# Modulated transformer block with gated attention branches and a feed-forward network

A Trainium2 kernel in Tile, and a series of changes to it. Each change is traced through the code, then its result is given.

The kernel modulates normalised activations, runs windowed attention and two gated branches, projects the result and applies a feed-forward network over two halves of 512 tokens. Each operand of the large products is split into a high and a low float32r tile, and three TensorE products per block accumulate in PSUM banks of the tags `mm` and `at`. The gate of feature blocks 2 to 7 uses seven block products per feature block (`GSTEP`), whose operand sums are made by `block_sums`, `gate_sums` and `gate_prep_b` and whose results are combined by `gate_evict`. Tagged pools supply the weights (`raw`, `wh`, `wl`), the streams (`hs`, `xs`) and the larger tiles (`mid`, `j`, `h`). The framework orders reads and writes of each tile, and while `in_order[0]` is set the engine calls also keep their program order.

## The inputs

The reference program's inputs, by name, type and shape:

~~~text
x: float32 [1, 1024, 1024]
c: float32 [1, 1024]
w_ada: float32 [1, 1024, 6144]
b_ada: float32 [1, 6144]
norm1_g: float32 [1, 1024]
w_in: float32 [1, 1024, 3840]
gm_v_g: float32 [1, 512]
gm_w_s: float32 [1, 8, 128, 128]
gm_b_s: float32 [1, 8, 128]
q_norm_g: float32 [1, 64]
k_norm_g: float32 [1, 64]
attn_sink: float32 [1, 8]
w_a: float32 [1, 512, 1024]
w_b: float32 [1, 512, 1024]
w_o: float32 [1, 1024, 1024]
norm2_g: float32 [1, 1024]
w_ffn_in: float32 [1, 1024, 5632]
w_ffn_out: float32 [1, 2816, 1024]
~~~

## The kernel

This version passes the check below. Parts that the changes do not touch are left out, as marked.

~~~python
from contextlib import ExitStack
import concourse.bass as bass
import concourse.tile as tile
from concourse import mybir
from concourse.masks import make_identity
from concourse._compat import with_exitstack
F32 = mybir.dt.float32
F32R = mybir.dt.float32r
BF16 = mybir.dt.bfloat16
AF = mybir.ActivationFunctionType
ALU = mybir.AluOpType
AX = mybir.AxisListType
PSUM = bass.MemoryType.PSUM
P = 128
D = 1024
S = 1024
KT = D // P
HALF = 512
NT = HALF // P
NB = S // P
GW = 512
GROUPS = 8
HD = 64
NH = 8
NKV = 2
QPK = NH // NKV
DFF = 2816
NF = DFF // P
EPS = 1e-6
NEG = -1e30
UNIT = 1024
FA, FB, FC = 2, 1, 4
# ... lines 33 to 56 left out
):
# ... lines 58 to 60 left out
        def __init__(self, eng):
            self.eng = eng
        def __getattr__(self, name):
            f = getattr(self.eng, name)
            def call(*args, **kw):
                ins = f(*args, **kw)
                if in_order[0]:
                    tc.keep_in_program_order(ins)
                return ins
            return call
    V, A, G, T = (Engine(e) for e in (nc.vector, nc.scalar, nc.gpsimd, nc.tensor))
    pool = lambda name, bufs=1, **kw: tc.tile_pool(name=name, bufs=bufs, **kw)
# ... lines 73 to 78 left out
    dram = ctx.enter_context(tc.tile_pool(name="dram", bufs=1, space=bass.MemoryType.DRAM))
# ... lines 80 to 83 left out
    def nm(s):
        n_names[0] += 1
        return f"{s}_{n_names[0]}"
    def mm_bank():
        return psum.tile([P, 512], F32, tag="mm", name=nm("mm"))
    def at_bank():
        return psum.tile([P, 512], F32, tag="at", name=nm("at"))
    def tmp(dt=F32):
        return t2.tile([P, 512], dt, tag="t2", name=nm("t2"))
    def stream(tag):
        return t2.tile([P, 512], F32, tag=tag, name=nm(tag), bufs=2)
    def midt(dt, shape):
        return mid.tile([P, 2048], dt, tag="mid", name=nm("mid")).rearrange(
            "p (a b) -> p a b", a=shape
        )
    def hid():
        return hpool.tile([P, 2048], F32R, tag="h", name=nm("h")).rearrange(
            "p (a b) -> p a b", a=4
        )
    jpools = []
    def jt(dt, shape):
        return jpools[0].tile([P, 2048], dt, tag="j", name=nm("j")).rearrange(
            "p (a b) -> p a b", a=shape
        )
    def sm(n, name):
        return small.tile([P, n], F32, tag=name, name=nm(name))
    def load(dst, src):
        tc.keep_in_program_order(nc.sync.dma_start(dst, src))
    def store(dst, src):
        nc.gpsimd.dma_start(dst, src)
    def after(ins, prev):
        if prev is not None:
            tc.add_manual_dep(
# ... lines 117 to 120 left out
    def raw_unit(src):
        r = wpool.tile([P, UNIT], F32, tag="raw", name=nm("raw"))
        load(r, src)
        return r
    def unit(src, eng=None, raw=None):
        r = raw if raw is not None else raw_unit(src)
        h = wpool.tile([P, UNIT], F32R, tag="wh", name=nm("wh"))
        l = wpool.tile([P, UNIT], F32R, tag="wl", name=nm("wl"))
# ... lines 129 to 131 left out
    def mm3(out, a, b, first, last):
        T.matmul(out, a[0], b[0], start=first, stop=False)
        T.matmul(out, a[0], b[1], start=False, stop=False)
        T.matmul(out, a[1], b[0], start=False, stop=last)
    ident = const.tile([P, P], F32, tag="ident", name="ident")
    make_identity(nc, ident)
    identr = const.tile([P, P], F32R, tag="identr", name="identr")
    V.tensor_copy(identr, ident)
    ones = const.tile([P, P], F32, tag="ones", name="ones")
    V.memset(ones, 1.0)
    zeros = const.tile([P, P], F32R, tag="zeros", name="zeros")
    V.tensor_scalar(zeros, ones, 0.0, None, op0=ALU.mult)
    nhalf = const.tile([P, 16], F32, tag="nhalf", name="nhalf")
    V.memset(nhalf, -0.5)
    epsc = const.tile([P, 1], F32, tag="epsc", name="epsc")
    V.memset(epsc, EPS)
    cc = const.tile([P, 72], F32, tag="cc", name="cc")
    bada, g1c, g2c, bsT = cc[:, :48], cc[:, 48:56], cc[:, 56:64], cc[:, 64:72]
    badap = const.tile([P, 48], F32, tag="badap", name="badap")
    def load_cond():
        crow = wpool.tile([P, UNIT], F32, tag="raw", name="crow")[0:1, :]
        load(crow, c.unsqueeze(0))
        load(cc, cols)
        return crow
    def silu_rows(crow):
        pcs = [at_bank() for _ in range(2)]
        for i, pc in enumerate(pcs):
            T.matmul(pc, ones[0:1, :], crow[:, i * 512 : (i + 1) * 512], start=True, stop=True)
        return pcs
    def silu_cond(pcs):
        for i, pc in enumerate(pcs):
            A.activation(silu_c[:, i * 512 : (i + 1) * 512], pc, AF.Silu)
    mod = const.tile([P, 48], F32, tag="mod", name="mod")
    acc_mod = const.tile([P, 48], F32, tag="acc_mod", name="acc_mod")
    SH1, SC1, GT1, SH2, SC2, GT2 = (8 * i for i in range(6))
    def ada_dot(r, col):
        V.scalar_tensor_tensor(
            out=r, in0=r, scalar=1.0, in1=silu_c, op0=ALU.mult, op1=ALU.mult,
            accum_out=acc_mod[:, col : col + 1],
        )
# ... lines 172 to 181 left out
    def ada_pair(k):
        r = midt(F32, 2)
        load(r.rearrange("p a b -> p (a b)"), w_ada1[k])
        return r
    x1d = dram.tile([D, S], F32, tag="x1d", name="x1d")
    NP = NF // 2
    wS = dram.tile([NP, P, 4 * HALF], F32, tag="wS", name="wS")
    tA = dram.tile([NP, P, 4 * HALF], F32, tag="tA", name="tA")
    tB = dram.tile([NP, P, 4 * HALF], F32, tag="tB", name="tB")
    rows_d = lambda n, name, w=HALF: dram.tile([n, P, w], F32, tag=name, name=name)
# ... lines 192 to 196 left out
    silu_c = cpool.tile([P, D], F32, tag="c", name="silu_c")
    rows = apool.tile([P, GW + 2 * HD + NH], F32, tag="rows", name="rows")
    vgain, gq, gk = rows[:, :GW], rows[:, GW : GW + HD], rows[:, GW + HD : GW + 2 * HD]
    sinkb = rows[:, GW + 2 * HD :]
    gqk = apool.tile([P, HD], F32, tag="gqk", name="gqk")
    nsink = apool.tile([P, NH], F32, tag="nsink", name="nsink")
    bias = apool.tile([P, NH, 384], BF16, tag="bias", name="bias")
    def attention_constants():
        load(rows, rowv.partition_broadcast(P))
        tc.keep_in_program_order(V.scalar_tensor_tensor(
            out=gqk, in0=gq, scalar=HD ** -0.5, in1=gk, op0=ALU.mult, op1=ALU.mult))
        V.tensor_scalar(nsink, sinkb, -1.0, None, op0=ALU.mult)
# ... lines 209 to 216 left out
    def build_bias(d0, d1, heads):
        for h in heads:
            V.scalar_tensor_tensor(
                out=bias[:, h, :], in0=d0, scalar=-(2.0 ** -(h + 1)), in1=d1, op0=ALU.mult,
                op1=ALU.add,
            )
    kbuf = apool.tile([P, 2, NKV, 5 * P], F32R, tag="kbuf", name="kbuf")
    def open_bank(bank, one, zero):
        T.matmul(bank, zero, one.unsqueeze(1).to_broadcast([P, 4, P]), start=True, stop=False)
    def rstd(sums, n, r):
        ms = sm(5, "ms")
        V.tensor_scalar(ms[:, :n], sums, 1.0 / D, EPS, op0=ALU.mult, op1=ALU.add)
        G.tensor_tensor(r[:, :n], ms[:, :n], nhalf[:, :n], op=ALU.pow)
    def col_rstd(ss, n, r):
        pt = at_bank()
        for i in range(n):
            T.matmul(pt[:, i : i + 1], ss[:, i * P : (i + 1) * P], ones[:, 0:1], start=True, stop=True)
        rstd(pt[:, :n], n, r)
    def spread(r, n):
        bc = at_bank()
        for i in range(n):
            T.matmul(bc[:, i * P : (i + 1) * P], r[:, i : i + 1].to_broadcast([P, P]), ident,
                     start=True, stop=True)
        return bc[:, : n * P]
    def ss_tile():
        return small.tile([P, 640], F32, tag="ss", name=nm("ss"), bufs=1)
    rcol = [const.tile([P, 5], F32, tag=f"rcol{i}", name=f"rcol{i}") for i in range(4)]
# ... lines 244 to 257 left out
    def split(src, dh, dl, eng=None):
        A.copy(dh, src)
        (eng or V).tensor_tensor(dl, src, dh.bitcast(F32), op=ALU.subtract)
# ... lines 261 to 276 left out
    def v_tile(ps):
        vt = attp.tile([P, 2, P], F32R, tag="vt", name=nm("vt"), bufs=5)
        for h in range(NKV):
            split(ps[:, h * HD : (h + 1) * HD], vt[:, h, h * HD : (h + 1) * HD],
                  vt[:, h, (1 - h) * HD : (2 - h) * HD])
        return vt
# ... lines 283 to 309 left out
    def q_mult(q, r):
        q3 = q.rearrange("p (h d) -> p h d", d=HD)
        V.tensor_tensor(q3, q3, r.unsqueeze(2).to_broadcast([P, NH, HD]), op=ALU.mult)
    def q_split(q):
        q3 = q.rearrange("p (h d) -> p h d", d=HD)
        out = []
        for g in range(2):
            qg = q3[:, g * 4 : g * 4 + 4, :]
            qhl = attp.tile([P, 512], F32R, tag="pt", name=nm("qhl"), bufs=6)
# ... lines 319 to 329 left out
    def window(b, koff):
        lo = max(b - 1, 0)
        hi = min(b + 1, NB - 1)
        return lo - koff, hi - lo + 1, (lo - b + 1) * P
    act = [None]
    def scores(b, koff, kv, qs):
# ... lines 336 to 340 left out
        for j in range(QPK):
# ... lines 342 to 345 left out
            lb = attp.tile([P, 384], F32, tag="lb", name=nm("lb"), bufs=8)[:, :n]
# ... lines 347 to 360 left out
    def normalise(lbs, es, den):
        V.tensor_tensor(den, den, es, op=ALU.add)
        V.reciprocal(den, den)
        for j in range(QPK):
            V.tensor_scalar(lbs[j], lbs[j], den[:, j : j + 1], None, op0=ALU.mult)
    def transposed(lbs):
        pts = []
        for c in range(0, lbs[0].shape[-1], P):
# ... lines 369 to 371 left out
            pH = attp.tile([P, 512], F32R, tag="pt", name=nm("pH"), bufs=6)
            pL = attp.tile([P, 512], F32R, tag="pt", name=nm("pL"), bufs=6)
# ... lines 374 to 391 left out
    EARLY = 6
    Q = HALF
    firsts, raw2 = {}, []
    def first_unit(i):
        r = raw_unit(w_gate[EARLY - 2 + i])
        h, l = (firsts[p][:, i * UNIT : (i + 1) * UNIT] for p in range(2))
        A.copy(h, r)
        V.tensor_tensor(l, r, h.bitcast(F32), op=ALU.subtract)
        return h, l
# ... lines 401 to 414 left out
    def ada_load():
        if ada_queue:
            col, gain = ada_queue.pop(0)
            ada_ahead.append((col, gain, raw_unit(w_ada2[col - GT1])))
    def ada_next(more=True):
        if not ada_ahead:
            return
        col, gain, r = ada_ahead.pop(0)
        ada_dot(r, col)
        ada_end(col, gain)
        if more:
            ada_load()
    ada_halves = []
    def ada_half_load(tag="hs"):
        if ada_queue:
            col, gain = ada_queue.pop(0)
            t = [stream(tag) for _ in range(2)]
            for i in range(2):
                load(t[i], w_ada2[col - GT1][:, i * 512 : (i + 1) * 512])
            ada_halves.append((col, gain, t))
    def ada_pair_load():
        i = ada_queue[0][0] - GT1
        t = midt(F32, 2)
        store(t, w_ada2[i : i + 2].rearrange("a p b -> p a b"))
        for j in range(2):
            col, gain = ada_queue.pop(0)
            ada_ahead.append((col, gain, t[:, j, :]))
    def ada_half(more=None):
        if not ada_halves:
            return
        col, gain, t = ada_halves.pop(0)
        part = sm(16, "part")[:, :1]
        for i, acc_col in enumerate((acc_mod[:, col : col + 1], part)):
            V.scalar_tensor_tensor(out=t[i], in0=t[i], scalar=1.0,
                                   in1=silu_c[:, i * 512 : (i + 1) * 512], op0=ALU.mult,
                                   op1=ALU.mult, accum_out=acc_col)
        added(acc_mod[:, col : col + 1], part)
        ada_end(col, gain)
        if more:
            ada_half_load(more)
    def x_rows(hf, k):
        return xT[k * P : (k + 1) * P, hf * HALF : (hf + 1) * HALF]
    def flat(t):
        return t.rearrange("p a b -> p (a b)")
    def added(dst, src):
        V.tensor_tensor(dst, dst, src, op=ALU.add)
    next_x = {}
    def x_square(i):
        if i == 0:
            next_x["ms"] = sm(8, "xms")
        t, c = i // 2, i % 2
        xk = stream("hs")
        load(xk, xr[t * P : (t + 1) * P, c * 512 : (c + 1) * 512])
        A.activation(xk, xk, AF.Square, accum_out=next_x["ms"][:, i : i + 1])
    def x_rstd():
        m = next_x["ms"].rearrange("p (t c) -> p t c", c=2)
        s = sm(4, "xs4")
        V.tensor_tensor(s, m[:, :, 0], m[:, :, 1], op=ALU.add)
        rstd(s, NT, rcol[1])
    dsh = const.tile([P, 16], F32, tag="dsh", name="dsh")[:, :4]
    blk = {}
    chunk = {}
    def block_load(k, name):
        if k < 4:
            chunk[name] = stream("hs" if name[0] == "a" else "xs")
            store(chunk[name], (x0d if name[0] == "a" else x1sd)[4 * int(name[1]) + k])
    def block_part(name, k, src, kind, bias=None):
        if k == 0:
            blk[name] = (kind(), kind())
        h, l = (x[:, k, :] for x in blk[name])
        if bias is None:
            A.copy(h, src)
            return lambda: V.tensor_tensor(l, src, h.bitcast(F32), op=ALU.subtract)
        A.activation(h, src, AF.Identity, bias=bias)
        return lambda: V.scalar_tensor_tensor(out=l, in0=src, scalar=bias, in1=h.bitcast(F32),
                                              op0=ALU.add, op1=ALU.subtract)
    def block_sums(k, part, kinds):
        c = slice(k, k + 1)
        a0, a1, b0, b1 = (chunk[x] for x in ("a0", "a1", "b0", "b1"))
        b11 = lambda: block_part("B11", k, a0, kinds[0], mod[:, SH1 + k : SH1 + k + 1])
        b21 = lambda: block_part("B21", k, a1, kinds[0], mod[:, SH1 + 4 + k : SH1 + 5 + k])
        t2 = lambda: block_part("T2", k, b1, kinds[1], mod[:, SH1 + 4 + k : SH1 + 5 + k])
        if k == 3 and part == 0:
            low = b11()
            V.tensor_tensor(b1, b1, b0, op=ALU.subtract)
            low1 = block_part("T3", k, b1, kinds[1], dsh[:, c])
            low()
            low2 = b21()
            low1()
            low2()
            for x in blk["B22"]:
                A.activation(x[:, k, :], x[:, k, :].bitcast(F32), AF.Copy, scale=-1.0)
            return
        if k == 3:
            V.tensor_tensor(b0, b0, a0, op=ALU.subtract)
            added(b1, a0)
            low = t2()
            V.tensor_tensor(a1, b1, a1, op=ALU.subtract)
            low1 = block_part("T4", k, a1, kinds[2])
            low()
            low = block_part("T1", k, b0, kinds[1])
            low1()
            low()
            return
        if part == 0:
            if k == 0:
                V.tensor_tensor(dsh, mod[:, SH1 + 4 : SH1 + 8], mod[:, SH1 : SH1 + 4], op=ALU.subtract)
            V.tensor_tensor(b1, b1, b0, op=ALU.subtract)
            low3 = block_part("T3", k, b1, kinds[1], dsh[:, c])
            V.tensor_tensor(b0, b0, a0, op=ALU.subtract)
            low1 = block_part("T1", k, b0, kinds[1])
            low3()
            added(b1, a0)
            low2 = t2()
            low1()
            low2()
            block_load(k + 1, "b0")
            for x in blk["B22"]:
                A.activation(x[:, k, :], x[:, k, :].bitcast(F32), AF.Copy, scale=-1.0)
            return
        low, low1 = b11(), b21()
        low()
        low1()
        block_load(k + 1, "a0")
        V.tensor_tensor(a1, b1, a1, op=ALU.subtract)
        low = block_part("T4", k, a1, kinds[2])
        block_load(k + 1, "b1")
        low()
        block_load(k + 1, "a1")
    raws, gunits, acc, held = {}, {}, {}, []
    def gate_load(d):
        raws[d] = raw_unit(w_ga[d]), raw_unit(w_gb[d])
    def gate_prep_a(d):
        gunits[d] = [unit(None, V, raws[d][0])]
    def gate_sums(d):
        r, b = raws[d]
        s1 = tmp()
        V.tensor_tensor(s1, b[:, :Q], b[:, Q:], op=ALU.add)
        added(b[:, :Q], r[:, :Q])
        raws[d] = r, b, s1
    def begin_split(src, n=UNIT):
        h, l = (wpool.tile([P, UNIT], F32R, tag=x, name=nm(x)) for x in ("wh", "wl"))
        A.copy(h, src)
        return (h, l), lambda: V.tensor_tensor(l, src, h.bitcast(F32), op=ALU.subtract)
    def gate_prep_b(d):
        w, low = begin_split(raws[d][1])
        h, l, s1 = tmp(F32R), tmp(F32R), raws[d][2]
        A.copy(h, s1)
        gunits[d] += [w, None, (h, l)]
        def rest():
            r = raws[d][0]
            added(r[:, :Q], s1)
            added(r[:, Q:], r[:, :Q])
            V.tensor_tensor(l, s1, h.bitcast(F32), op=ALU.subtract)
        return low, rest
    def gate_prep_c(d):
        gunits[d][2], low = begin_split(raws.pop(d)[0])
        return low
    GSTEP = ((0, 0, "B11", 0), (1, 0, "T3", 1), (0, 1, "B21", 0), (2, 0, "T2", 2),
             (1, 1, "T4", 1), (3, 0, "T1", 2), (2, 1, "B22", 2))
    def gate_step(d, i):
        u, part, name, b = GSTEP[i]
        first = i in (0, 1, 3)
        if first:
            acc[d, b] = at_bank() if b == 2 else mm_bank()
        w, t, bank = gunits[d][u], blk[name], acc[d, b]
        for k in range(4):
            ks = slice(part * Q + k * P, part * Q + (k + 1) * P)
            for j, (p, q) in enumerate(((0, 0), (0, 1), (1, 0))):
                T.matmul(bank, w[p][:, ks], t[q][:, k, :], start=first and k + j == 0,
                         stop=k == 3 and j == 2, skip_group_check=True)
    gate_t, base_t, branch_t = {}, {}, {}
    def gate_evict(d, i):
        bank, g, c = acc[d, GSTEP[i][3]], gate_t.get(d), base_t.get(d)
        if i == 0:
            base_t[d] = stream("xs")
            A.copy(base_t[d], bank)
            gate_t[d] = midt(F32, 4)
        elif i == 2:
            A.activation(g[:, 0, :], bank, AF.Tanh, scale=0.5)
        else:
            o = g[:, (3, None, 1, 1, 3, 2)[i - 1], :]
            x, op = (bank, ALU.add) if i in (1, 4) else (o if i == 5 else c, ALU.subtract)
            V.tensor_tensor(o, x, (o if i == 4 else c) if x is bank else bank, op=op)
            if i > 3:
                A.activation(o, o, AF.Tanh, scale=0.5 if i == 6 else -0.5)
    def branch_load(d):
        branch_t[d] = midt(F32, 4)
        store(flat(branch_t[d]), pd[d])
    def gating(d, hf=None, out=None):
        g, b = gate_t[d], branch_t[d]
        cs = slice(0, 4) if hf is None else slice(2 * hf, 2 * hf + 2)
        V.scalar_tensor_tensor(out=g[:, cs, :], in0=g[:, cs, :], scalar=1.0, in1=b[:, cs, :],
                               op0=ALU.add, op1=ALU.mult)
        for h in range(2) if hf is None else (hf,):
            o = g[:, 2 * h, :] if out is None or h else out
            V.tensor_tensor(o, g[:, 2 * h, :], g[:, 2 * h + 1, :], op=ALU.add)
            if out is None or h:
                store(md[h][d], o)
    def half(hf):
        base = hf * NT
        koff = 0 if hf == 0 else NT - 1
        if hf == 0:
# ... lines 618 to 646 left out
            root = sm(5, "ms")
            A.activation(root, total[:, : NT + 1], AF.Sqrt, scale=1.0 / D, bias=epsc)
            ada_dot(r[:, 0, :], SC1)
            ada_end(SC1, g1c[:, 0:1])
            ada_dot(r[:, 1, :], SH1)
            V.reciprocal(rcol[0], root)
            wq = unit(None, V, wq0)
            wk = [wpool.tile([P, UNIT], F32R, tag=x, name=nm(x)) for x in ("wh", "wl")]
# ... lines 655 to 673 left out
        for k in range(KT):
            if hf == 0:
                x = xt[k]
                h4 = hl4[:, k, :]
                sh = mod[:, SH1 + k : SH1 + k + 1]
                if 0 < k < KT - 1:
                    r = ada_pair(k + 1)
                V.scalar_tensor_tensor(out=x, in0=x, scalar=mod[:, SC1 + k : SC1 + k + 1], in1=rb,
                                       op0=ALU.mult, op1=ALU.mult)
                ada_end(SH1 + k)
                A.activation(hH[k // 4][:, k % 4, :], x[:, :HALF], AF.Identity, bias=sh)
                if k == 0:
# ... lines 686 to 746 left out
        for b in range(3):
            w = 512 if hf == 0 and b < 2 else 256
            r = attp.tile([P, 512], F32, tag="pt", name=nm("kraw"), bufs=6)
# ... lines 750 to 765 left out
        def prepare(eng=G):
            if srcs:
                units.append(unit(srcs.pop(0), eng))
        def begin_unit():
            r = raw_unit(srcs.pop(0))
            h, l = (wpool.tile([P, UNIT], F32R, tag=x, name=nm(x)) for x in ("wh", "wl"))
# ... lines 772 to 774 left out
        def prepare_due():
            for _ in range(due[0]):
                prepare()
            due[0] = 0
        def gate_part(wg, pg, ks):
            for k in ks:
                kc = slice(k * P, (k + 1) * P)
                mm3(pg, (wg[0][:, kc], wg[1][:, kc]),
                    (hH[k // 4][:, k % 4, :], hL[k // 4][:, k % 4, :]), k == 0, k == KT - 1)
        def gate(wg):
            pg = mm_bank()
            gate_part(wg, pg, range(KT))
            return pg
# ... lines 788 to 809 left out
        def fill(n):
            for _ in range(n):
                if fillers:
                    f = fillers.pop(0)
                    f[0](*f[1:])
        if hf == 0:
            def x_spread():
                bc = spread(rcol[1], NT)
                next_x["rb"] = ss_tile()[:, :HALF]
                A.copy(next_x["rb"], bc)
            xks = {}
            def x_load(k):
                xks[k] = stream(("hs", "xs")[k % 2])
                load(xks[k], xT[k * P : (k + 1) * P, HALF:])
            def x_mod(k):
# ... lines 825 to 829 left out
                if k < KT:
                    xk = xks[k]
                    V.scalar_tensor_tensor(out=xk, in0=xk, scalar=mod[:, SC1 + k : SC1 + k + 1],
                                           in1=next_x["rb"], op0=ALU.mult, op1=ALU.mult)
                    store(x1sd[k], xk)
                    A.activation(h_next[0][k // 4][:, k % 4, :], xk, AF.Identity,
                                 bias=mod[:, SH1 + k : SH1 + k + 1])
                if k:
                    x_low(k - 1)
            def x_low(k):
                hi, lo = (t[k // 4][:, k % 4, :] for t in h_next)
                V.scalar_tensor_tensor(out=lo, in0=xks.pop(k),
                                       scalar=mod[:, SH1 + k : SH1 + k + 1],
                                       in1=hi.bitcast(F32), op0=ALU.add, op1=ALU.subtract)
        vps = [mm_bank() for _ in range(NT)]
# ... lines 845 to 855 left out
        kdt = mid.tile([P, 2048], F32, tag="mid", name=nm("kd")).rearrange(
# ... lines 857 to 876 left out
        def q_step(s):
            i, kv = work[s]
            return scores(base + i, koff, kv, qs[i // 2][:, (i % 2) * 8 : (i % 2) * 8 + 8, :])
# ... lines 880 to 904 left out
        for s in range(nw):
            if s:
                prepare_due()
                sc = q_step(s)
                pts = transposed(st)
                den = exps(*sc, work[s][1])
            fill(FA)
            if hf == 0 and 0 < s < 7:
                x_square(s + 1)
            if hf == 0 and s == 7:
                x_rstd()
            if hf == 1 and 0 < s < 6:
                ada_half("hs" if s < 5 else None)
            elif hf == 1 and s == 0:
                ada_half_load()
            normalise(sc[0], sc[2], den)
            if s == 0:
                end_unit()
            st = sc[0]
            if s == nw - 1:
                for vg in vgs:
                    act[0] = after(A.activation(vg, vg, AF.Gelu_apprx_tanh), act[0])
                for t, vg in enumerate(vgs[:3]):
                    V.tensor_tensor_reduce(
                        out=stream("hs"), in0=vg, in1=vg, op0=ALU.mult, op1=ALU.add,
                        scale=1.0, scalar=0.0, accum_out=vr[:, t : t + 1])
            if s:
                i, kv = work[s - 1]
                values(base + i, koff, kv, pts, vts, i, oH, oL)
            if s == nw - 1:
                A.activation(stream("hs"), vgs[3], AF.Square, accum_out=vr[:, 3:])
                for vg in vgs[:2]:
                    V.tensor_tensor(vg, vg, vgain, op=ALU.mult)
# ... lines 938 to 945 left out
        for t, vg in enumerate(vgs):
            cs = slice(t * HD, (t + 1) * HD)
            v3 = vg.rearrange("p (g d) -> p g d", d=HD)
            A.activation(vH[:, :, cs], v3, AF.Identity, scale=vr[:, t : t + 1])
            V.scalar_tensor_tensor(
                out=vL[:, :, cs], in0=v3, scalar=vr[:, t : t + 1], in1=vH[:, :, cs].bitcast(F32),
# ... lines 952 to 974 left out
        def gate_act(pg):
            sg = tmp()
            A.activation(sg, pg, AF.Tanh, scale=0.5)
            return sg
        sgs = [gate_act(pg) for pg in gates0]
# ... lines 980 to 993 left out
            x_load(0)
            x_load(1)
            jobs.extend((k, lambda k=k: x_mod(k)) for k in range(KT))
            jobs.append((7, lambda: x_mod(KT)))
        else:
            apool_ctx.close()
            jpools.append(ffn_ctx.enter_context(pool("j", 6, reuse_waits="tile")))
            kinds = (lambda: midt(F32R, 4)), (lambda: jt(F32R, 4)), hid
            blk["B22"] = (hH[1], hL[1])
            for x in ("b0", "a0", "b1", "a1"):
                block_load(0, x)
            jobs.extend((2 * k + p, lambda k=k, p=p: block_sums(k, p, kinds))
                        for k in range(4) for p in range(2))
        for d in range(KT):
            in_order[0] = d < 2
            if 0 < d < KT - 1:
                wab.append(unit(None, V, abr.pop(0)))
                if d + 2 + hf < KT:
                    abr.append(raw_unit(w_ab[d + 2 + hf]))
            elif d:
                if hf == 0:
                    early.append(unit(None, V, early_raw[0]))
                else:
                    gate_sums(2)
                    for low in gate_prep_b(2):
                        low()
            if hf and d == 5:
                gate_load(2)
            if hf and d == 6:
                gate_prep_a(2)
# ... lines 1024 to 1043 left out
            if d < 2:
                V.tensor_tensor(ms[0], ms[0], ms[1], op=ALU.add)
                store(md[hf][d], ms[0])
            in_order[0] = False
            while jobs and jobs[0][0] <= d:
                jobs.pop(0)[1]()
            if hf == 0:
                ada_next(d < 4)
                if d > 5:
                    early_raw.append(raw_unit((w_q[0], w_kv[0])[d - 6]))
# ... lines 1054 to 1057 left out
    def held_projection():
        w, t = held.pop()
        pb = at_bank()
        for k in range(4):
            kc = slice(k * P, (k + 1) * P)
            mm3(pb, (w[0][:, kc], w[1][:, kc]), (t[0][:, k, :], t[1][:, k, :]), k == 0, k == 3)
        c = tmp()
        A.copy(c, pb)
        nc.scalar.dma_start(pd[KT - 1][:, 2 * Q : 3 * Q], c)
    m0 = []
    def m_tiles(kind):
        return [(kind(F32R, 4), kind(F32R, 4)) for _ in range(2)]
    m_src = {}
    def m_load(m, hf, k, t=None):
        m_src[k] = t = stream("hs") if t is None else t
        store(t, md[hf][k])
    def m_split(m, k):
        h, l = (x[:, k % 4, :] for x in m[k // 4])
        split(m_src.pop(k), h, l)
    ada_half_load()
    for d in range(2, KT):
        last = d == KT - 1
        in_order[0] = True
        if d == 2:
            gate_step(d, 0)
            gate_evict(d, 0)
            gate_step(d, 1)
            held_projection()
            low_c = gate_prep_c(d)
            gate_evict(d, 1)
            low_c()
            gate_load(d + 1)
            gate_step(d, 2)
            gate_evict(d, 2)
            branch_load(d)
            branch_load(d + 1)
            gate_step(d, 3)
            gate_evict(d, 3)
            gate_prep_a(d + 1)
            gate_step(d, 4)
            gate_evict(d, 4)
            gate_sums(d + 1)
            low_b, low_s = gate_prep_b(d + 1)
            gate_step(d, 5)
            gate_evict(d, 5)
            low_b()
            low_s()
            ada_half("hs")
            continue
        gate_step(d, 0)
        gate_evict(d, 0)
        gate_step(d - 1, 6)
        low_c = gate_prep_c(d)
        gate_evict(d - 1, 6)
        low_c()
        if not last:
            gate_load(d + 1)
        gate_step(d, 1)
        gate_evict(d, 1)
        gate_step(d, 2)
        gate_evict(d, 2)
        if d > 2:
            if last:
# ... lines 1121 to 1127 left out
        if not last:
            branch_load(d + 1)
            ada_half("hs")
        gate_step(d, 3)
        gate_evict(d, 3)
        if not last:
            gate_prep_a(d + 1)
        else:
            wo_next = unit(w_o[0], V)
            for k in (0, 1):
                m_split(m0, k)
                m_load(m0, 0, k + 2)
        gate_step(d, 4)
        gate_evict(d, 4)
        if not last:
            gate_sums(d + 1)
            low_b, low_s = gate_prep_b(d + 1)
        else:
            m_split(m0, 6)
            for k in (2, 3):
                m_split(m0, k)
                m_load(m0, 0, k + 2)
            m_src[7] = tmp()
            gating(d, 0, m_src[7])
        gate_step(d, 5)
        gate_evict(d, 5)
        if not last:
            low_b()
            if d in (3, 4, 5):
                ada_half("hs")
            low_s()
            ada_half("hs" if d < KT - 2 else None)
    in_order[0] = False
    for k in (4, 5, 7):
        m_split(m0, k)
    gate_step(KT - 1, 6)
    gate_evict(KT - 1, 6)
    gating(KT - 1, 1)
    m = m0
    for hf in range(2):
        if hf == 1:
            h2[0] = [[hid(), hid()], [hid(), hid()]]
            x1B.extend([midt(F32, 4), midt(F32, 4)])
            h2m.extend([midt(F32, 4), midt(F32, 4)])
            for part in range(2):
                firsts[part] = flat(jt(F32R, 4))
        ss = ss_tile()[:, :HALF]
        def mod2(d):
            xk = stream("hs")
            load(xk, x1d[d * P : (d + 1) * P, :HALF])
            hi, lo = (t[d // 4][:, d % 4, :] for t in h2[0])
            modulate(xk, rb, d, SC2, SH2, hi, lo, h2m[d // 4][:, d % 4, :])
        for d in range(KT):
            wo = wo_next
            if d < KT - 1:
                wo_next = unit(w_o[d + 1])
            elif hf == 0:
                wo_next = unit(w_o[0])
            else:
                raw1 = raw_unit(w_gate[1])
                raw2.append(raw_unit(w_gate[2]))
            if hf == 1 and d == 6:
                early.append(unit(w_gate[0], V))
            in_order[0] = hf == 1 and d > 5
            if hf == 1 and d in (2, 4):
                early.append(first_unit(d // 2 - 1))
            xk = stream("xs")
            load(xk, x_rows(hf, d))
            pw = mm_bank()
            for k in range(KT):
                if hf == 1 and (d, k) == (2, 0):
                    col_rstd(sums[0], NT, rcol[2])
                if hf == 1 and (d, k) == (3, 3):
                    rb = spread(rcol[2], NT)
                kc = slice(k * P, (k + 1) * P)
                mm3(pw, (wo[0][:, kc], wo[1][:, kc]),
                    (m[k // 4][0][:, k % 4, :], m[k // 4][1][:, k % 4, :]), k == 0, k == KT - 1)
            if hf == 1:
                if d < 2:
                    ada_half(None if d else "hs")
                for i in {3: (0, 1), 4: (2,), 5: (3, 4), 6: (5,), 7: (6,)}.get(d, ()):
                    mod2(i)
            x1 = tmp() if hf == 0 else x1B[d // 4][:, d % 4, :]
            V.scalar_tensor_tensor(out=x1, in0=pw, scalar=mod[:, GT1 + d : GT1 + d + 1], in1=xk,
                                   op0=ALU.mult, op1=ALU.add)
            sumsq(x1, d == 0, ss)
            store(x1d[d * P : (d + 1) * P, hf * HALF : (hf + 1) * HALF], x1)
            if hf == 0:
                if d == 0:
                    m1 = m_tiles(jt)
                else:
                    m_split(m1, d - 1)
                m_load(m1, 1, d)
                if d == KT - 1:
                    m_split(m1, d)
                if d in (0, 2):
                    ada_pair_load()
                if 0 < d < 5:
                    ada_next(False)
                if d == 7:
                    ada_half_load()
            if hf == 1 and d == KT - 1:
                mod2(d)
                early.append(unit(None, V, raw1))
        in_order[0] = False
        sums.append(ss)
        if hf == 0:
            m = m1
    assert not ada_queue
    def fpt(name):
        return jt(F32R, 4)
    B11, B21 = ((h2[0][0][q], h2[0][1][q]) for q in range(2))
    T1, T2 = ((fpt(f"{n}h"), fpt(f"{n}l")) for n in ("tt1", "tt2"))
    def split_low(src, h, l):
        V.tensor_tensor(l, src, h.bitcast(F32), op=ALU.subtract)
    def split2(src, h, l):
        A.copy(h, src)
        split_low(src, h, l)
    def pool_dma(dst, src):
        nc.gpsimd.dma_start(dst, src)
    def dma(dst, src):
        nc.sync.dma_start(dst, src)
    def wtiles(n=UNIT):
        h = wpool.tile([P, UNIT], F32R, tag="wh", name=nm("wh"))
        l = wpool.tile([P, UNIT], F32R, tag="wl", name=nm("wl"))
        return h[:, :n], l[:, :n]
    RG, RU, U = {}, {}, {}
    def gate_raw(f):
        r = wpool.tile([P, UNIT], F32, tag="raw", name=nm("raw"))
        dma(r, w_gate[f])
        return r
    def load_gate(f):
        if f < NF:
            RG[f] = gate_raw(f)
        else:
            fetch(f - NF)
    def load_up(f):
        if f < NF:
            RU[f] = ups[f % 2]
            dma(RU[f], w_up[f])
    def prep(f, u, part):
        g, r = RG[f], RU.get(f)
        if part == 0:
            if u == 1:
                V.tensor_tensor(ws[:, Q:], r[:, :Q], r[:, Q:], op=ALU.add)
                V.scalar_tensor_tensor(out=ws[:, :Q], in0=ws[:, Q:], scalar=-1.0, in1=g[:, :Q],
                                       op0=ALU.mult, op1=ALU.subtract)
            elif u == 2:
                V.tensor_tensor(ws[:, Q:], g[:, :Q], r[:, :Q], op=ALU.add)
                V.tensor_tensor(ws[:, :Q], g[:, Q:], ws[:, :Q], op=ALU.subtract)
# ... lines 1278 to 1286 left out
    STEPS = ((0, 0, "B11", "a", True), (0, 1, "B21", "b", True), (1, 0, "T2", "a", False),
             (1, 1, "T1", "c", True), (2, 1, "T3", "a", False), (2, 0, "B22", "c", False),
             (3, 0, "T4", "a", False))
    BLK = {"B11": B11, "B21": B21, "T1": T1, "T2": T2}
    banks, keep, hidden = {}, {}, {}
    def product(f, i):
        u, part, t, b, first = STEPS[i]
        t = BLK[t]
        if first:
# ... lines 1296 to 1298 left out
        for k in range(4):
            ks = slice(part * Q + k * P, part * Q + (k + 1) * P)
            h, l = w[0][:, ks], w[1][:, ks]
            x, y = t[0][:, k, :], t[1][:, k, :]
# ... lines 1303 to 1305 left out
    def plain_row(f):
        o = banks[f, "x"] = at_bank()
        w = U[f, 3]
        for part, t in enumerate((B11, B21)):
            for k in range(4):
                ks = slice(part * Q + k * P, part * Q + (k + 1) * P)
                for j, (p, q) in enumerate(((0, 0), (0, 1), (1, 0))):
                    T.matmul(o, w[p][:, ks], t[q][:, k, :], start=part + k + j == 0,
                             stop=part == 1 and k == 3 and j == 2)
    def hidden_tiles(f):
        e, t = divmod(f, 2)
        if e not in hidden:
            hidden[e] = [mid.tile([P, 2048], F32, tag="mid", name=nm("hid"))]
        o = hidden[e][0]
        return [o[:, i * Q : (i + 1) * Q] for i in (2 * t, 2 * t + 1)]
    def evict_plain(f):
        V.tensor_tensor(hidden_tiles(f)[0], banks[f, "x"], keep[f, "s"], op=ALU.mult)
# ... lines 1323 to 1352 left out
    def run_later(n):
        for _ in range(n):
            if later:
                later.pop(0)()
    def hidden_sums(f):
        e, t = divmod(f, 2)
        if t == 0:
            hidden[e].append(mid.tile([P, 2048], F32, tag="mid", name=nm("hid")))
# ... lines 1361 to 1374 left out
    def load_out(e):
        wo_raw[e] = mid.tile([P, 2048], F32, tag="mid", name=nm("wo"))
        for t in range(2):
            pool_dma(wo_raw[e][:, t * UNIT : (t + 1) * UNIT], w_out[2 * e + t])
    def out_sums(e, part):
        w = wo_raw[e]
        a11, a21, a12, a22 = (w[:, i * Q : (i + 1) * Q] for i in range(4))
# ... lines 1382 to 1386 left out
    SHA = lambda k: mod[:, SH2 + k : SH2 + k + 1]
    chain = []
    def scaled(x, k, col, rb):
        V.scalar_tensor_tensor(out=x[:, k, :], in0=x[:, k, :], scalar=mod[:, SC2 + col : SC2 + col + 1],
                               in1=rb, op0=ALU.mult, op1=ALU.mult)
    def low(src, t, k):
        V.tensor_tensor(t[1][:, k, :], src, t[0][:, k, :].bitcast(F32), op=ALU.subtract)
    def t1_sum(k):
        V.tensor_tensor(X0[:, k, :], h2m[0][:, k, :], X0[:, k, :], op=ALU.subtract)
        A.copy(T1[0][:, k, :], X0[:, k, :])
    def t2_sum(k):
        V.scalar_tensor_tensor(out=X0[:, k, :], in0=X1[:, k, :], scalar=SHA(k + 4),
                               in1=X0[:, k, :], op0=ALU.add, op1=ALU.add)
        A.copy(T2[0][:, k, :], X0[:, k, :])
    def t34_sum(q, k):
        m = h2m[q][:, k, :]
        V.scalar_tensor_tensor(out=m, in0=X0[:, k, :], scalar=SHA(k + 4 * q), in1=m,
                               op0=ALU.subtract, op1=ALU.subtract)
        A.copy(BLK[("T3", "T4")[q]][0][:, k, :], m)
    def b22_low(k):
        t = BLK["B22"]
        V.scalar_tensor_tensor(out=t[1][:, k, :], in0=X1[:, k, :], scalar=SHA(k + 4),
                               in1=t[0][:, k, :].bitcast(F32), op0=ALU.add, op1=ALU.subtract)
    def b22_high(k):
        A.activation(BLK["B22"][0][:, k, :], X1[:, k, :], AF.Identity, bias=SHA(k + 4))
# ... lines 1412 to 1440 left out
    def run_chain(n):
        for _ in range(n):
            if chain:
                chain.pop(0)()
    PLAIN = ((0, 3),)
# ... lines 1446 to 1450 left out
    def prepare(to, n=99):
        while n and done[0] < min(len(parts), 2 * to + 2):
            (f, u), p = parts[done[0]]
            prep(f, u, p)
            done[0] += 1
            n -= 1
    def out_row(e, t, d):
        return w_out[2 * e + t][:, d * Q : (d + 1) * Q]
    def blk(x, i):
        return lambda e: x[e][:, i * Q : (i + 1) * Q]
    OUT = (
# ... lines 1462 to 1472 left out
    def fetch(n):
        if n < len(work):
            i, e = work[n]
            if outp:
                r = outp[0].tile([P, UNIT], F32, tag="raw2", name=nm("raw2"))
            else:
                r = wpool.tile([P, UNIT], F32, tag="raw", name=nm("raw"))
# ... lines 1480 to 1482 left out
    def split_step(n):
        if n < len(work):
            if n % 5 < 3:
                ready[n] = wtiles()
            else:
                ready[n] = [outp[0].tile([P, UNIT], F32R, tag=f"o{x}", name=nm(f"o{x}"), bufs=2)
                            for x in "hl"]
            split2(raws[n], *ready[n])
    with tc.manual_schedule():
        U[4, 0], U[5, 0], U[0, 0], U[1, 0] = early
        buf = mid.tile([P, 2048], F32, tag="mid", name=nm("ws"))
        ws, ups = buf[:, :UNIT], (buf[:, UNIT:], cpool.tile([P, UNIT], F32, tag="c", name="ru"))
# ... lines 1495 to 1575 left out
        def load_acc(q, hf):
            acc[q][hf] = midt(F32, 4)
            pool_dma(acc[q][hf], x1d[q * HALF : (q + 1) * HALF, hf * HALF : (hf + 1) * HALF]
                .rearrange("(a p) t -> p a t", p=P))
        def put(q, hf, d):
            (dma if (q, hf) == (0, 1) else pool_dma)(
                outT[(4 * q + d) * P : (4 * q + d + 1) * P, hf * HALF : (hf + 1) * HALF],
                acc[q][hf][:, d, :])
        def finish(i, d, bank):
            gt = mod[:, GT2 + d : GT2 + d + 1]
            if i == 0:
# ... lines 1587 to 1656 left out
    def ft(w):
        k, n = w.shape
        return w.reshape(k // 128, 128, n // 128, 128).transpose(2, 1, 0, 3).reshape(n // 128, 128, k)
    def tm(w, kk):
        k, n = w.shape
        return w.reshape(k // 128 // kk, kk, 128, n).transpose(0, 2, 1, 3).reshape(-1, 128, kk * n)
    def col(v):
        return v.reshape(-1, 128).T
# ... lines 1665 to 1695 left out
def kernel(**inputs):
# ... lines 1697 to 1703 left out
    for name, a in _layout(inputs).items():
        arrays[f"in_{name}_dram"] = a
        args.append(nc.dram_tensor(f"in_{name}_dram", a.shape, _mybir.dt.from_np(a.dtype), kind="ExternalInput").ap())
    args.append(nc.dram_tensor("out_0_dram", (1024, 1024), _mybir.dt.float32, kind="ExternalOutput").ap())
# ... lines 1708 to 1713 left out
~~~

## The check

Each version is built for the chip and then run in the instruction-level simulator with its race detector on. The run must end, and the outputs must be finite and agree with the reference within bounds. A version can fail by a data race (a PSUM bank conflict among them), a semaphore race, a deadlock, NaN or inf, wrong values, a read of memory that it has not written, or a refusal by the build. The simulator fills memory that was never written with NaN and refuses most reads of bytes that still belong to an earlier tile. Tile gives a tile its slot at its first write; tiles of one tag take their slots in the order in which the code first writes them, while other ready work may be reordered; a deadlock over slots is found when the kernel is built.

## Change 1, to the kernel above

~~~diff
--- before.py
+++ after.py
@@ -551,6 +551,8 @@
         s1 = tmp()
         V.tensor_tensor(s1, b[:, :Q], b[:, Q:], op=ALU.add)
         added(b[:, :Q], r[:, :Q])
+        added(r[:, :Q], s1)
+        added(r[:, Q:], r[:, :Q])
         raws[d] = r, b, s1
     def begin_split(src, n=UNIT):
         h, l = (wpool.tile([P, UNIT], F32R, tag=x, name=nm(x)) for x in ("wh", "wl"))
@@ -561,12 +563,7 @@
         h, l, s1 = tmp(F32R), tmp(F32R), raws[d][2]
         A.copy(h, s1)
         gunits[d] += [w, None, (h, l)]
-        def rest():
-            r = raws[d][0]
-            added(r[:, :Q], s1)
-            added(r[:, Q:], r[:, :Q])
-            V.tensor_tensor(l, s1, h.bitcast(F32), op=ALU.subtract)
-        return low, rest
+        return low, lambda: V.tensor_tensor(l, s1, h.bitcast(F32), op=ALU.subtract)
     def gate_prep_c(d):
         gunits[d][2], low = begin_split(raws.pop(d)[0])
         return low
~~~

The two in-place sums into `r` move from `rest()` in `gate_prep_b` to the end of `gate_sums`, and the second callable that `gate_prep_b` returns is now only the remaining subtraction. Two things are to be checked: whether every read of the unsummed `r`, including those of `unit` in `gate_prep_a`, comes before the moved sums, and whether `s1` and `r` reach `gate_prep_b` and `gate_prep_c` with the values they had.

`gate_prep_a(2)` stands under `if hf and d == 6:`, and `gate_sums(2)` runs in the `elif d:` branch one iteration later. In the gate loop `gate_prep_a(d + 1)` precedes `gate_step(d, 4)`, and `gate_sums(d + 1)` follows `gate_evict(d, 4)`. Inside `gate_sums` the other read of the unsummed tile, `added(b[:, :Q], r[:, :Q])`, is the line above the moved sums. Every read of the old `r` therefore stands earlier in the code, and the framework holds each in-place write behind the earlier reads of the same tile.

`s1` is written once, from the two halves of `b`. The moved sums only read it, so `A.copy(h, s1)` and the remaining subtraction see the same values. `begin_split(raws[d][1])` reads `b`, which the moved lines do not write.

The two sums keep their order: the first half gains `s1`, then the second half gains the new first half. `begin_split(raws.pop(d)[0])` in `gate_prep_c` comes later and reads that `r`. `gate_prep_b` still returns two callables, which the two calls in the gate loop unpack and the call `gate_prep_b(2)` runs in a loop.

Verdict: it passes the check.

Result: the version passed the check.

## Change 2, on top of change 1

~~~diff
--- before.py
+++ after.py
@@ -532,7 +532,8 @@
             for x in blk["B22"]:
                 A.activation(x[:, k, :], x[:, k, :].bitcast(F32), AF.Copy, scale=-1.0)
             return
-        low, low1 = b11(), b21()
+        low = block_part("B11", k, a0, kinds[0], mod[:, SH1 + k : SH1 + k + 1])
+        low1 = block_part("B21", k, a1, kinds[0], mod[:, SH1 + 4 + k : SH1 + 5 + k])
         low()
         low1()
         block_load(k + 1, "a0")
@@ -910,10 +911,6 @@
                 x_square(s + 1)
             if hf == 0 and s == 7:
                 x_rstd()
-            if hf == 1 and 0 < s < 6:
-                ada_half("hs" if s < 5 else None)
-            elif hf == 1 and s == 0:
-                ada_half_load()
             normalise(sc[0], sc[2], den)
             if s == 0:
                 end_unit()
@@ -1076,9 +1073,9 @@
         last = d == KT - 1
         in_order[0] = True
         if d == 2:
+            gate_step(d, 1)
             gate_step(d, 0)
             gate_evict(d, 0)
-            gate_step(d, 1)
             held_projection()
             low_c = gate_prep_c(d)
             gate_evict(d, 1)
@@ -1150,7 +1147,7 @@
         gate_evict(d, 5)
         if not last:
             low_b()
-            if d in (3, 4, 5):
+            if d in (3, 4, 5, 6):
                 ada_half("hs")
             low_s()
             ada_half("hs" if d < KT - 2 else None)
@@ -1192,9 +1189,9 @@
             load(xk, x_rows(hf, d))
             pw = mm_bank()
             for k in range(KT):
-                if hf == 1 and (d, k) == (2, 0):
+                if hf == 1 and (d, k) == (1, 4):
                     col_rstd(sums[0], NT, rcol[2])
-                if hf == 1 and (d, k) == (3, 3):
+                if hf == 1 and (d, k) == (2, 6):
                     rb = spread(rcol[2], NT)
                 kc = slice(k * P, (k + 1) * P)
                 mm3(pw, (wo[0][:, kc], wo[1][:, kc]),
@@ -1202,7 +1199,7 @@
             if hf == 1:
                 if d < 2:
                     ada_half(None if d else "hs")
-                for i in {3: (0, 1), 4: (2,), 5: (3, 4), 6: (5,), 7: (6,)}.get(d, ()):
+                for i in {2: (0,), 3: (1, 2), 4: (3,), 5: (4,), 6: (5,), 7: (6,)}.get(d, ()):
                     mod2(i)
             x1 = tmp() if hf == 0 else x1B[d // 4][:, d % 4, :]
             V.scalar_tensor_tensor(out=x1, in0=pw, scalar=mod[:, GT1 + d : GT1 + d + 1], in1=xk,
@@ -1217,9 +1214,11 @@
                 m_load(m1, 1, d)
                 if d == KT - 1:
                     m_split(m1, d)
-                if d in (0, 2):
+                if d in (0, 2, 4, 5):
                     ada_pair_load()
-                if 0 < d < 5:
+                if d:
+                    ada_next(False)
+                if d == 7:
                     ada_next(False)
                 if d == 7:
                     ada_half_load()
~~~

The `ada_half` calls leave the attention loop for later places, `gate_step(d, 1)` goes first at `d == 2`, and `col_rstd`, `spread` and `mod2` move earlier. Two things are to be checked: whether `ada_queue` empties with every `mod` column finished before its reader, and whether the `mid` slots can be granted to the added `ada_pair_load` tiles while the projection's other `mid` tiles are live.

From the second half's attention on, the version it starts from pops 5 columns in that loop, 12 around the gate loop, 4 by pairs and 2 by the last half loads: 23. The new code pops 0, 13 (1 + 1 + 4 + 4 + 3), 8 and 2, again 23, so `assert not ada_queue` still holds. The consumers match: 13 `ada_half` calls in the gate loop, 8 `ada_next(False)` calls, and 2 `ada_half` calls at `d < 2`. The lines that fill the queue are left out, but `w_ada2[i : i + 2]` needs neighbouring columns, which fits a queue that starts at `GT1` and keeps the columns of each group of eight in order; the pops before the projection then cover the eight `GT1` columns. Every column is finished before `mod2(0)` at `d == 2`, which also follows `spread` at `(2, 6)`.

Pair tiles are requested at `d` 0, 2, 4 and 5 and last read at 2, 4, 6 and 7. Each request precedes that iteration's `ada_next`, so two are live at 2, at 4 and at 5. The earlier code already had two at 2. Inside that loop `m1` comes from `jt` and `x1` from `tmp()`; `x1B` and `h2m` are requested only after the last pair is read.

Verdict: it passes the check.

Result: the version passed the check.

## Change 3, on top of change 2

~~~diff
--- before.py
+++ after.py
@@ -532,8 +532,7 @@
             for x in blk["B22"]:
                 A.activation(x[:, k, :], x[:, k, :].bitcast(F32), AF.Copy, scale=-1.0)
             return
-        low = block_part("B11", k, a0, kinds[0], mod[:, SH1 + k : SH1 + k + 1])
-        low1 = block_part("B21", k, a1, kinds[0], mod[:, SH1 + 4 + k : SH1 + 5 + k])
+        low, low1 = b11(), b21()
         low()
         low1()
         block_load(k + 1, "a0")
@@ -1090,6 +1089,10 @@
             gate_prep_a(d + 1)
             gate_step(d, 4)
             gate_evict(d, 4)
+            branch_load(d)
+            branch_load(d + 1)
+            gate_step(d, 2)
+            gate_evict(d, 2)
             gate_sums(d + 1)
             low_b, low_s = gate_prep_b(d + 1)
             gate_step(d, 5)
~~~

The inlined `block_part` calls become `b11()` and `b21()`, and two `branch_load` calls, `gate_step(d, 2)` and `gate_evict(d, 2)` are added after `gate_evict(d, 4)`. Two things are to be checked: whether `acc[2, 0]` holds each of its products exactly once when `g[:, 0, :]` is last written, and whether the `mid` slots allow the `branch_t` tiles the code now requests.

`GSTEP[2]` is `(0, 1, "B21", 0)`, and `first` is true only for `i in (0, 1, 3)`. All 12 matmuls of `gate_step(d, 2)` therefore run with `start` false on `acc[2, 0]`. The diff adds this step after `gate_evict(d, 4)`, but the earlier `gate_step(d, 2)` after `gate_load(d + 1)` stays. Between the two, no line rebinds `acc[2, 0]` or starts a group in its bank.

The Trainium skill's page "PSUM — Partial Sum Buffer" says that a matmul without `first_mm` adds where the written bit is set, and step 0 set the bits. With the unit's halves `a1` and `a2`, the bank holds `a1·B11 + a2·B21` after the first pass and `a1·B11 + 2·a2·B21` after the second. The second `gate_evict(d, 2)` puts the `Tanh` of half that sum over the correct `g[:, 0, :]`.

The `mid` slots are no obstacle. The first `branch_t` tiles for 2 and 3 are only written, so their slots free, and the new ones load the same `pd` rows. `gating` then reads the doubled term, and `md[0][2]` carries wrong values into the output.

Verdict: it gives wrong values.

Result: the version gave wrong values.

~~~text
output 0 (1, 1024, 1024): relative error 1.035e-01 (under 2e-2 is asked for); farthest at (0, 294, 638): -41.87697982788086 for -1.2309048175811768
~~~
